# First output-projection tile read directly from the merged buffer, and slot-table construction split into two halves

A Trainium2 kernel in raw Bass, reviewed for correctness before it was run.

## The reference

~~~python
import jax, jax.numpy as jnp
from jax import lax
import numpy as np
D_MODEL = 1024
BATCH = 1
SEQ = 1024
DEPTH = 1
GLA_HEADS = 4
GLA_DK = 64
GLA_DV = 128
GLA_GATE_RANK = 16
GLA_GATE_TAU = 16.0
GLA_CHUNK = 64
DIFF_HEADS = 4
DIFF_DH = 64
DIFF_DV = 2 * DIFF_DH
ROPE_THETA = 500000.0
ROPE_DIM = DIFF_DH // 4
Q_BLOCK = 128
NEG_INF = -1e30
GLA_QK_W = GLA_HEADS * GLA_DK
GLA_V_W = GLA_HEADS * GLA_DV
DIFF_QK_W = DIFF_HEADS * 2 * DIFF_DH
DIFF_V_W = DIFF_HEADS * DIFF_DV
IN_SIZES = (GLA_QK_W, GLA_QK_W, GLA_V_W, GLA_V_W, GLA_GATE_RANK,
            DIFF_QK_W, DIFF_QK_W, DIFF_V_W, D_MODEL, D_MODEL)
D_IN = sum(IN_SIZES)
N_GROUPS = 4
EXPERTS_PER_GROUP = 8
N_EXPERTS = N_GROUPS * EXPERTS_PER_GROUP
TOP_K = 2
D_EXPERT = 512
MOE_BLOCK = 128
NORM_EPS = 1e-6
N_MOD = 6
kernel_name = "hybrid_gla_diffattn_hmoe_block"
def rms_norm(x, gain):
    xf = x.astype(jnp.float32)
    y = xf * lax.rsqrt(jnp.mean(xf * xf, axis=-1, keepdims=True) + NORM_EPS)
    return (y * gain.astype(jnp.float32)).astype(x.dtype)
def rope_tables(positions):
    half = ROPE_DIM // 2
    inv_freq = ROPE_THETA ** (-jnp.arange(half, dtype=jnp.float32) / half)
    ang = positions.astype(jnp.float32)[:, :, None] * inv_freq
    return jnp.cos(ang)[:, :, None, None, :], jnp.sin(ang)[:, :, None, None, :]
def partial_rope(x, cos, sin):
    half = ROPE_DIM // 2
    xr = x[..., :ROPE_DIM].astype(jnp.float32)
    x1, x2 = xr[..., :half], xr[..., half:]
    rot = jnp.concatenate([x1 * cos - x2 * sin, x2 * cos + x1 * sin], axis=-1)
    return jnp.concatenate([rot.astype(x.dtype), x[..., ROPE_DIM:]], axis=-1)
def gla_chunked(q, k, v, log_a):
    B, S, H, _ = q.shape
    N = S // GLA_CHUNK
    def to_chunks(t):
        return t.astype(jnp.float32).reshape(B, N, GLA_CHUNK, H, -1).transpose(0, 3, 1, 2, 4)
    q, k, v, g = to_chunks(q), to_chunks(k), to_chunks(v), to_chunks(log_a)
    b = jnp.cumsum(g, axis=3)
    b_last = b[:, :, :, -1:, :]
    q_in = q * jnp.exp(b)
    k_in = k * jnp.exp(-b)
    causal = jnp.tril(jnp.ones((GLA_CHUNK, GLA_CHUNK), dtype=bool))
    att = jnp.where(causal, jnp.einsum('bhnck,bhnsk->bhncs', q_in, k_in), 0.0)
    o_intra = jnp.einsum('bhncs,bhnsv->bhncv', att, v)
    s_chunk = jnp.einsum('bhnsk,bhnsv->bhnkv', k * jnp.exp(b_last - b), v)
    decay = jnp.exp(b_last[:, :, :, 0, :])
    def step(state, inp):
        d, s_c = inp
        return state * d[..., None] + s_c, state
    init = jnp.zeros((B, H, GLA_DK, GLA_DV), jnp.float32)
    _, s_prev = lax.scan(step, init, (jnp.moveaxis(decay, 2, 0), jnp.moveaxis(s_chunk, 2, 0)))
    s_prev = jnp.moveaxis(s_prev, 0, 2)
    o = o_intra + jnp.einsum('bhnck,bhnkv->bhncv', q_in, s_prev)
    return o.transpose(0, 2, 3, 1, 4).reshape(B, S, H, GLA_DV)
def gla_branch(q, k, v, r, a_lr, alpha_up, alpha_b, out_g):
    B, S, _ = q.shape
    q = q.reshape(B, S, GLA_HEADS, GLA_DK) * (GLA_DK ** -0.5)
    k = k.reshape(B, S, GLA_HEADS, GLA_DK)
    v = v.reshape(B, S, GLA_HEADS, GLA_DV)
    log_a = jax.nn.log_sigmoid((a_lr @ alpha_up + alpha_b).astype(jnp.float32)) / GLA_GATE_TAU
    o = gla_chunked(q, k, v, log_a.reshape(B, S, GLA_HEADS, GLA_DK)).astype(v.dtype)
    o = rms_norm(o, out_g) * jax.nn.silu(r.reshape(B, S, GLA_HEADS, GLA_DV))
    return o.reshape(B, S, GLA_V_W)
def diff_branch(q, k, v, cos, sin, q_g, k_g, lq1, lk1, lq2, lk2, out_g, lambda_init):
    B, S, _ = q.shape
    q = partial_rope(rms_norm(q.reshape(B, S, DIFF_HEADS, 2, DIFF_DH), q_g), cos, sin)
    k = partial_rope(rms_norm(k.reshape(B, S, DIFF_HEADS, 2, DIFF_DH), k_g), cos, sin)
    q = q.transpose(0, 2, 3, 1, 4)
    k = k.transpose(0, 2, 3, 1, 4)
    v = v.reshape(B, S, DIFF_HEADS, DIFF_DV).transpose(0, 2, 1, 3)
    f32 = jnp.float32
    lam = (jnp.exp(jnp.sum(lq1.astype(f32) * lk1.astype(f32)))
           - jnp.exp(jnp.sum(lq2.astype(f32) * lk2.astype(f32))) + lambda_init)
    n_blk = S // Q_BLOCK
    qb = q.reshape(B, DIFF_HEADS, 2, n_blk, Q_BLOCK, DIFF_DH).transpose(3, 0, 1, 2, 4, 5)
    key_idx = jnp.arange(S)
    scale = DIFF_DH ** -0.5
    def one_block(args):
        q_blk, blk = args
        s = jnp.einsum('bhcqd,bhckd->bhcqk', q_blk, k, preferred_element_type=f32) * scale
        q_idx = blk * Q_BLOCK + jnp.arange(Q_BLOCK)
        s = jnp.where(key_idx[None, :] <= q_idx[:, None], s, NEG_INF)
        p = jax.nn.softmax(s, axis=-1)
        a = p[:, :, 0] - lam * p[:, :, 1]
        return jnp.einsum('bhqk,bhkv->bhqv', a.astype(v.dtype), v)
    o = lax.map(one_block, (qb, jnp.arange(n_blk)))
    o = o.transpose(1, 0, 3, 2, 4).reshape(B, S, DIFF_HEADS, DIFF_DV)
    o = rms_norm(o, out_g) * (1.0 - lambda_init)
    return o.reshape(B, S, DIFF_V_W)
def hier_moe(h, w_rg, b_rg, w_re, b_re, w1, w3, w2):
    B, S, D = h.shape
    T = B * S
    xf = h.reshape(T, D)
    p_g = jax.nn.softmax((xf @ w_rg + b_rg).astype(jnp.float32), axis=-1)
    p_top, g_idx = lax.top_k(p_g, 1)
    e_logits = (xf @ w_re + b_re).astype(jnp.float32).reshape(T, N_GROUPS, EXPERTS_PER_GROUP)
    e_in = e_logits[jnp.arange(T), g_idx[:, 0]]
    pe_top, e_loc = lax.top_k(jax.nn.softmax(e_in, axis=-1), TOP_K)
    pe_top = pe_top / jnp.sum(pe_top, axis=-1, keepdims=True)
    weights = p_top * pe_top
    expert_ids = g_idx * EXPERTS_PER_GROUP + e_loc
    A = T * TOP_K
    flat_e = expert_ids.reshape(A)
    flat_tok = jnp.repeat(jnp.arange(T, dtype=jnp.int32), TOP_K)
    flat_w = weights.reshape(A)
    order = jnp.argsort(flat_e)
    sorted_e = flat_e[order]
    counts = jnp.bincount(flat_e, length=N_EXPERTS)
    starts = jnp.cumsum(counts) - counts
    padded = ((counts + MOE_BLOCK - 1) // MOE_BLOCK) * MOE_BLOCK
    pad_ends = jnp.cumsum(padded)
    pad_starts = pad_ends - padded
    dest = pad_starts[sorted_e] + (jnp.arange(A) - starts[sorted_e])
    NB = (A + N_EXPERTS * (MOE_BLOCK - 1) + MOE_BLOCK - 1) // MOE_BLOCK
    P = NB * MOE_BLOCK
    slot_tok = jnp.full((P,), T, jnp.int32).at[dest].set(flat_tok[order])
    slot_w = jnp.zeros((P,), jnp.float32).at[dest].set(flat_w[order])
    block_e = jnp.minimum(jnp.searchsorted(pad_ends, jnp.arange(NB) * MOE_BLOCK, side='right'),
                          N_EXPERTS - 1)
    x_pad = jnp.concatenate([xf, jnp.zeros((1, D), xf.dtype)], axis=0)
    xb = x_pad[slot_tok].reshape(NB, MOE_BLOCK, D)
    def expert_block(args):
        xi, e = args
        return (jax.nn.silu(xi @ w1[e]) * (xi @ w3[e])) @ w2[e]
    yb = lax.map(expert_block, (xb, block_e)).reshape(P, D)
    yb = (yb * slot_w[:, None]).astype(h.dtype)
    out = jnp.zeros((T + 1, D), h.dtype).at[slot_tok].add(yb)[:T]
    return out.reshape(B, S, D)
def setup_inputs(seed: int = 0) -> dict:
    key = jax.random.key(seed)
    ks = jax.random.split(key, 32)
    L, D = DEPTH, D_MODEL
    def nrm(k, shape, scale):
        return jax.random.normal(k, shape, jnp.float32) * scale
    def gain(k, shape):
        return 1.0 + 0.01 * jax.random.normal(k, shape, jnp.float32)
    offsets = jax.random.randint(ks[2], (BATCH, 1), 0, 1024, dtype=jnp.int32)
    return {
        "x": nrm(ks[0], (BATCH, SEQ, D), 1.0),
        "c": nrm(ks[1], (BATCH, D), 1.0),
        "positions": offsets + jnp.arange(SEQ, dtype=jnp.int32)[None, :],
        "ada_w": nrm(ks[3], (L, D, N_MOD * D), D ** -0.5),
        "ada_b": nrm(ks[4], (L, N_MOD * D), 0.02),
        "norm1_g": gain(ks[5], (L, D)),
        "norm2_g": gain(ks[6], (L, D)),
        "w_in": nrm(ks[7], (L, D, D_IN), D ** -0.5),
        "gla_alpha_up": nrm(ks[8], (L, GLA_GATE_RANK, GLA_QK_W), GLA_GATE_RANK ** -0.5),
        "gla_alpha_b": nrm(ks[9], (L, GLA_QK_W), 0.1),
        "gla_out_g": gain(ks[10], (L, GLA_DV)),
        "diff_q_g": gain(ks[11], (L, DIFF_DH)),
        "diff_k_g": gain(ks[12], (L, DIFF_DH)),
        "diff_lq1": nrm(ks[13], (L, DIFF_DH), 0.1),
        "diff_lk1": nrm(ks[14], (L, DIFF_DH), 0.1),
        "diff_lq2": nrm(ks[15], (L, DIFF_DH), 0.1),
        "diff_lk2": nrm(ks[16], (L, DIFF_DH), 0.1),
        "diff_out_g": gain(ks[17], (L, DIFF_DV)),
        "w_branch_a": nrm(ks[18], (L, GLA_V_W, D), GLA_V_W ** -0.5),
        "w_branch_b": nrm(ks[19], (L, DIFF_V_W, D), DIFF_V_W ** -0.5),
        "w_out": nrm(ks[20], (L, D, D), D ** -0.5),
        "router_group_w": nrm(ks[21], (L, D, N_GROUPS), D ** -0.5),
        "router_group_b": nrm(ks[22], (L, N_GROUPS), 0.01),
        "router_expert_w": nrm(ks[23], (L, D, N_EXPERTS), D ** -0.5),
        "router_expert_b": nrm(ks[24], (L, N_EXPERTS), 0.01),
        "expert_w1": nrm(ks[25], (L, N_EXPERTS, D, D_EXPERT), D ** -0.5),
        "expert_w3": nrm(ks[26], (L, N_EXPERTS, D, D_EXPERT), D ** -0.5),
        "expert_w2": nrm(ks[27], (L, N_EXPERTS, D_EXPERT, D), D_EXPERT ** -0.5),
    }
def reference(x, c, positions, ada_w, ada_b, norm1_g, norm2_g, w_in, gla_alpha_up, gla_alpha_b,
              gla_out_g, diff_q_g, diff_k_g, diff_lq1, diff_lk1, diff_lq2, diff_lk2, diff_out_g,
              w_branch_a, w_branch_b, w_out, router_group_w, router_group_b, router_expert_w,
              router_expert_b, expert_w1, expert_w3, expert_w2):
    B, S, D = x.shape
    cos, sin = rope_tables(positions)
    c_act = jax.nn.silu(c)
    split_idx = np.cumsum(IN_SIZES)[:-1].tolist()
    for l in range(DEPTH):
        lambda_init = 0.8 - 0.6 * float(np.exp(-0.3 * l))
        mod = (c_act @ ada_w[l] + ada_b[l]).reshape(B, N_MOD, D)
        shift1, scale1, gate1, shift2, scale2, gate2 = [mod[:, i, None, :] for i in range(N_MOD)]
        h = rms_norm(x, norm1_g[l]) * (1.0 + scale1) + shift1
        u = h @ w_in[l]
        (g_q, g_k, g_v, g_r, g_lr, d_q, d_k, d_v, gate_a, gate_b) = jnp.split(u, split_idx, axis=-1)
        o_a = gla_branch(g_q, g_k, g_v, g_r, g_lr, gla_alpha_up[l], gla_alpha_b[l], gla_out_g[l])
        o_b = diff_branch(d_q, d_k, d_v, cos, sin, diff_q_g[l], diff_k_g[l], diff_lq1[l],
                          diff_lk1[l], diff_lq2[l], diff_lk2[l], diff_out_g[l], lambda_init)
        merged = (jax.nn.sigmoid(gate_a) * (o_a @ w_branch_a[l])
                  + jax.nn.sigmoid(gate_b) * (o_b @ w_branch_b[l]))
        x = x + gate1 * (merged @ w_out[l])
        h2 = rms_norm(x, norm2_g[l]) * (1.0 + scale2) + shift2
        y = hier_moe(h2, router_group_w[l], router_group_b[l], router_expert_w[l],
                     router_expert_b[l], expert_w1[l], expert_w3[l], expert_w2[l])
        x = x + gate2 * y
    return x
_drawn_inputs = setup_inputs
def setup_inputs(seed=0):
    import zlib
    import numpy as np
    out = dict(_drawn_inputs(seed))
    spreads = {}
    factors = {'norm1_g': 3.61,
     'gla_out_g': 28.446,
     'diff_q_g': 8.0,
     'diff_k_g': 8.0,
     'diff_lq1': 5.275,
     'diff_lk1': 8.0,
     'diff_lq2': 5.263,
     'diff_lk2': 6.476,
     'diff_out_g': 145.105,
     'router_group_b': 25.008,
     'router_expert_b': 35.544,
     'norm2_g': 8.0}
    for name, (base, spread) in spreads.items():
        noise = np.random.default_rng([zlib.crc32(name.encode()), seed]).standard_normal(out[name].shape)
        drawn = base * np.exp(spread * noise) if base else spread * noise
        out[name] = __import__('jax').numpy.asarray(drawn.astype(out[name].dtype))
    for name, factor in factors.items():
        out[name] = (out[name] * factor).astype(out[name].dtype)
    return out
~~~

## The kernel before

This version passed the check below.

Parts that the change does not touch are left out, as marked.

~~~python
from contextlib import ExitStack
import numpy as np
import concourse.bass as bass
from concourse import mybir
ALU = mybir.AluOpType
ACT = mybir.ActivationFunctionType
AX = mybir.AxisListType
F32 = mybir.dt.float32
BF16 = mybir.dt.bfloat16
I32 = mybir.dt.int32
U32 = mybir.dt.uint32
ds = bass.ds
P = 128
T = 1024
D = 1024
NT = T // P
KT = D // P
NH = 4
DK = 64
DV = 128
HW = NH * DV
RANK = 16
CH = 64
TAU = 16.0
ROPE = 16
HALF = ROPE // 2
THETA = 500000.0
EPS = 1e-6
LAMBDA_INIT = 0.8 - 0.6 * float(np.exp(-0.3 * 0))
NEG = -1e30
NG, EPG = 4, 8
NE = NG * EPG
DE = 512
NR = NG + NE
MAXOV = (2 * T) // P - 1
NBLK = NE + MAXOV
PAD = 2 * P
O_GQK, O_GV, O_GR, O_GLR = 0, 512, 1024, 1536
O_DQ, O_DK, O_DV, O_GA, O_GB = 1552, 2064, 2576, 3088, 4112
INV_FREQ = [float(f) for f in
            (np.float32(THETA) ** (-np.arange(HALF, dtype=np.float32) / np.float32(HALF)))]
TWO_PI_HI = 6.28125
TWO_PI_LO = float(2 * np.pi - 6.28125)
PI = 3.14159
SEMS = """
# ... lines 46 to 64 left out
N_EARLY = 9
N_SMALL = 14
def build(nc, io, out):
    with ExitStack() as ctx:
        def sb(name, shape, dt=F32):
            return ctx.enter_context(nc.sbuf_tensor(name, shape, dt))
        s = {n: ctx.enter_context(nc.semaphore(n)) for n in SEMS}
# ... lines 72 to 77 left out
        xn_rows = nc.dram_tensor("xn_rows", [T + PAD, D], F32, kind="Internal").ap()
        PS = ctx.enter_context(nc.psum_tensor("PS", [P, 8, 512], F32))
# ... lines 80 to 82 left out
        HT = sb("HT", [P, 8192])
# ... lines 84 to 86 left out
        WK = sb("WK", [P, 4096])
# ... lines 88 to 164 left out
        U = R1[:, :].rearrange("p (t n) -> p t n", t=NT)
# ... lines 166 to 175 left out
        E = R4[:, 2048:6144].rearrange("p (u c n) -> p u c n", u=2, c=2)
# ... lines 177 to 184 left out
        G, EB, ENB, EKD = (R2[:, 2048 * i:2048 * (i + 1)].rearrange("p (t n) -> p t n", t=NT)
# ... lines 186 to 234 left out
        def _(sp_):
# ... lines 236 to 240 left out
            def load_ada(g, j, dynamic):
                if dynamic or g * KT + j >= 4:
                    e.wait_ge(s["ada_done"], g * KT + j - 3)
                e.dma_start(aw[j % 4], ada_v[:, j, ds(g * 2048, 2048)]).then_inc(ada_ld[j % 4], 16)
            e.dma_start(cact[:, 0, :], io["c"].rearrange("(p j) -> p j", j=KT)).then_inc(s["c_ld"], 16)
            load_ada(0, 0, False)
# ... lines 247 to 288 left out
            def load_gw(u, f):
                for k0, nk, src in ((0, 8, w_in_v[:, :, ds(O_GA + f * P, P)]),
                                    (8, 8, w_in_v[:, :, ds(O_GB + f * P, P)]),
                                    (16, 4, io["w_branch_a"].rearrange("(k p) n -> p k n", p=P)[:, :, ds(f * P, P)]),
                                    (20, 4, io["w_branch_b"].rearrange("(k p) n -> p k n", p=P)[:, :, ds(f * P, P)])):
                    e.dma_start(gw[u][:, k0:k0 + nk, :], src).then_inc(gw_ld[u], 16)
            e.wait_ge(s["w_ld"], 16 * 6)
# ... lines 296 to 302 left out
            with e.Fori(2, KT // 2) as i:
                for u in range(2):
                    e.wait_ge(s["g_free"], 2 * (2 * i + u) + 2)
                    load_gw(u, 2 * i + u)
            e.wait_ge(s["oa_norm"], NT)
            e.wait_ge(s["oa_tr"], NT)
            e.dma_start(wout, io["w_out"].rearrange("(k p) n -> p k n", p=P)).then_inc(s["wout_ld"], 16)
            e.dma_start(w2b[0], w2_v[0]).then_inc(w2_ld[0], 16)
            e.wait_ge(s["g_mm"], 2 * KT)
            e.wait_ge(s["g_free"], 4 + 2 * KT)
            for u in range(2):
                e.dma_start(xh[u], x_v[u]).then_inc(xh_ld[u], 16)
# ... lines 315 to 348 left out
            with e.If(n_ov > 0):
                with e.Fori(0, n_ov) as j:
                    ex = e.value_load(ovf[0:1, ds(j, 1)], min_val=0, max_val=NE - 1)
                    e.wait_ge(s["m2_mm"], NE + j + 1)
                    e.dma_start(w13[0][:, 0], w1_v[ex]).then_inc(w13_ld[0], 16)
# ... lines 354 to 360 left out
        def _(e):
# ... lines 362 to 373 left out
            e.affine_select(out=ident[:, :], in_=ident[:, :], compare_op=ALU.not_equal, fill=1.0,
                            base=0, pattern=[[-1, P]], channel_multiplier=1)
            e.affine_select(out=causal_neg[:, :], in_=causal_neg[:, :], compare_op=ALU.is_ge, fill=NEG,
                            base=0, pattern=[[-1, P]], channel_multiplier=1)
            e.affine_select(out=tri[:, :], in_=tri[:, :], compare_op=ALU.is_ge, fill=0.0,
                            base=0, pattern=[[1, P]], channel_multiplier=-1)
            for n in range(NT - 1):
                e.memset(thr128[:, n:n + 1], float(P * (n + 1)))
            e.tensor_copy(iota_e[:, :], iota_i)
            e.tensor_copy(pos_e[:, :], pos_i)
            e.tensor_copy(thr[:, :], iota_i[:, 0:MAXOV]).then_inc(s["mask0"], 1)
            e.wait_ge(s["mask0"], 2)
            e.memset(tri[0:CH, CH:P], 0.0)
            e.memset(blk[0:CH, 0:CH], 1.0 / TAU)
            e.tensor_copy(identb[:, :], ident[:, :]).then_inc(s["mask0"], 1)
            e.wait_ge(s["mask0"], 3)
            e.memset(blk[CH:P, CH:P], 1.0 / TAU).then_inc(s["mask0"], 1)
            e.wait_ge(s["mask0"], 4)
            e.tensor_sub(suf[:, :], blk[:, :], tri[:, :]).then_inc(s["consts_done"], 1)
            e.wait_ge(s["qT_done"], NT)
            e.wait_ge(s["kT_done"], NT)
            def stage_head(h):
                wait_apart(e, (s["scores_ready"], h * NT + 1))
                e.tensor_copy(qs, qT[:, h, :])
                e.tensor_copy(ks, kT[:, h, :]).then_inc(s["head_staged"], 1)
            stage_head(0)
            e.memset(WK[0:32, 2048:3072], 1.0).then_inc(s["alr_ones"], 1)
            with e.Fori(1, NH) as h:
                stage_head(h)
            e.wait_ge(s["dec_mm"], 1)
            e.wait_ge(s["obT_done"], NT)
            e.memset(attS[0], 0.0)
            e.memset(attS[1], 0.0)
            e.memset(S_in[0], 0.0).then_inc(s["gla_zero"], 1)
            e.wait_ge(s["gv_moved"], 1)
            with e.Fori(0, NT // 2) as i:
                for u in range(2):
                    t = 2 * i + u
                    wait_apart(e, (s["gla_o"], t + 1))
                    e.tensor_copy(vcp[u], U[:, t, 1024:1536]).then_inc(s["gla_vcopy"], 1)
            e.wait_ge(s["g_free"], 4 + 2 * KT)
            with e.Fori(0, NT // 2) as i:
                for u in range(2):
                    t = 2 * i + u
                    wait_apart(e, (s["mo_mm"], t + 1))
                    e.tensor_copy(ms[u], mT[:, :, ds(t * P, P)]).then_inc(s["ms_ready"], 1)
            e.wait_ge(s["mo_mm"], 2 + NT)
            e.memset(onesb, 1.0)
            e.memset(before, 1.0)
            e.memset(earlier, 1.0).then_inc(s["mask0"], 1)
            e.wait_ge(s["mask0"], 5)
            e.affine_select(out=before, in_=before, compare_op=ALU.is_gt, fill=0.0,
                            base=0, pattern=[[1, P]], channel_multiplier=-1)
            e.affine_select(out=earlier, in_=earlier, compare_op=ALU.is_gt, fill=0.0,
                            base=0, pattern=[[1, NE], [-1, NE]], channel_multiplier=0).then_inc(s["mask0"], 1)
            e.iota(slot_row_i, pattern=[[1, P]], base=-P, channel_multiplier=0)
            e.iota(pad_tok_i.rearrange("p (b u) -> p b u", u=2), pattern=[[0, NB1 // 2], [P, 2]], base=T, channel_multiplier=1)
            e.iota(starts_i, pattern=[[P, NB1]], base=0, channel_multiplier=0)
            e.iota(tok_i.rearrange("p (k t) -> p k t", k=2), pattern=[[0, 2], [P, NT]], base=0,
                   channel_multiplier=1).then_inc(s["mask0"], 1)
            e.wait_ge(s["mask0"], 7)
            e.tensor_copy(slot_row, slot_row_i)
            e.tensor_copy(pad_tok, pad_tok_i[:, 0:NBLK])
            e.tensor_copy(starts, starts_i)
            e.tensor_copy(tok_col, tok_i).then_inc(s["mask0"], 1)
            e.wait_ge(s["tab_done"], 1)
            for u in range(2):
                e.wait_ge(x1_st[u], 16 * NT // 2)
                e.wait_ge(xn_st[u], 16 + 16 * NT // 2)
            e.wait_ge(s["pad_st"], 64)
            def gather(n, u):
                wait_apart(e, (s["m_tr"], n + 1))
                e.tensor_copy(tig[:, u, :], tab_tok[:, ds(n, 1)]).then_inc(s["tig_ready"], 1)
                wait_apart(e, (s["tig_ready"], n + 1))
                e.indirect_dma_start(xg[u], None, xn_rows,
                                     bass.IndirectOffsetOnAxis(tig[:, u, :], 0)).then_inc(xg_ld[u], 16)
            def scatter(n, u, k):
                if not isinstance(k, int) or k > 0:
                    wait_apart(e, (sc_done[u], 16 * k))
                e.tensor_copy(tis[:, u, :], tab_tok[:, ds(n, 1)]).then_inc(s["tis_ready"], 1)
                wait_apart(e, (s["tis_ready"], n + 1), (s["m_y"], n + 2))
                e.indirect_dma_start(out, bass.IndirectOffsetOnAxis(tis[:, u, :], 0), yb[u], None,
# ... lines 456 to 477 left out
        def _(e):
# ... lines 479 to 543 left out
            def attend(h, between):
# ... lines 545 to 566 left out
                def weigh(i):
                    e.wait_ge(s["aT_done"], h * NT + i + 2)
                    e.wait_ge(s["att_o_done"], h * NT + i + 2)
                    for j in range(i + 1):
                        last = mm(bank(6)[:, 0:DV], attnT[i % 2][:, j * P:(j + 1) * P],
                                  U[:, j, ds(1024 + h * DV, DV)], j == 0, j == i)
                    last.then_inc(s["att_o"], 1)
                scores(0)
# ... lines 575 to 589 left out
            def early_gate(f, x, half, b):
                e.wait_ge(gw_ld[1 - f], 64)
                for k in range(KT):
                    last = mm(bank(b), gw[1 - f][:, 8 * x + k, :], hT[:, k, ds(half * 512, 512)], k == 0, k == KT - 1)
                last.then_inc(s["early_mm"], 1)
            e.wait_ge(s["att_o_done"], 2 + NH * NT)
# ... lines 596 to 678 left out
                    last = mm(bank(b), gw[1 - f][:, k0 + k, :], src[:, k, half * 512:(half + 1) * 512], k == 0, k == 3)
                return last
            e.wait_ge(s["gla_attS"], NT)
            e.wait_ge(s["gla_out_state"], 1 + NT)
            e.wait_ge(s["early_sig"], 8)
            e.wait_ge(s["gla_o_done"], 1 + NT)
            for f in (1, 0):
                for half in range(2):
                    early_branch(f, half, obT, 20, 4 * half + 3 - 2 * f)
            for t in range(NT):
                e.wait_ge(s["oa_norm"], t + 1)
                if t >= 2:
                    e.wait_ge(s["oaT_done"], t - 1)
                for h in range(NH):
                    last = nc.tensor.transpose(bank(4 * (t % 2))[:, h * P:(h + 1) * P],
                                               U[:, t, 1024 + h * P:1024 + (h + 1) * P], ident[:, :])
                last.then_inc(s["oa_tr"], 1)
            e.wait_ge(s["oaT_done"], NT)
            for f in (1, 0):
                for half in range(2):
                    early_branch(f, half, oaT, 16, 4 * half + 2 - 2 * f).then_inc(s["g_mm"], 1)
            with e.Fori(1, KT // 2) as i:
                for u in range(2):
                    e.wait_ge(gw_ld[u], 64 * (i + 1))
                    for half in range(2):
                        e.wait_ge(s["g_free"], 2 * (2 * i + u) + half + 3)
                        tok = slice(half * 512, (half + 1) * 512)
                        for b, (k0, nk, src) in enumerate(((0, 8, hT), (8, 8, hT), (16, 4, oaT), (20, 4, obT))):
                            for k in range(nk):
                                last = mm(bank(4 * half + b), gw[u][:, k0 + k, :], src[:, k, tok],
                                          k == 0, k == nk - 1)
                        last.then_inc(s["g_mm"], 1)
            e.wait_ge(s["wout_ld"], 16)
            e.wait_ge(s["g_free"], 4 + 2 * KT)
            def out_proj(t, u, half):
                if half == 0:
                    e.wait_ge(s["ms_ready"], t + 1)
                    e.wait_ge(s["mo_gated"], t + 1)
                for k in range(KT):
                    last = mm(bank(2 * u + half), ms[u][:, k, :], wout[:, k, half * 512:(half + 1) * 512],
                              k == 0, k == KT - 1)
                if half == 1:
                    last.then_inc(s["mo_mm"], 1)
            def turn_h2(t, u):
                e.wait_ge(s["xn2_ready"], t + 1)
                e.wait_ge(s["h2_evd"], t + 1)
                e.wait_ge(s["h2_eva"], t + 1)
                for k in range(KT):
                    last = nc.tensor.transpose(bank(4 + k // 4)[:, (k % 4) * P:(k % 4 + 1) * P],
                                               xn[u][:, k * P:(k + 1) * P], ident[:, :])
                last.then_inc(s["h2_tr"], 1)
            def route(t, u):
                e.wait_ge(s["h2_evd"], t + 2)
                e.wait_ge(s["h2_eva"], t + 2)
                e.wait_ge(s["rt_done"], t + 1)
                for k in range(KT):
                    last = mm(bank(6)[:, 0:NR], h2T[u][:, k, :], wr[:, k, :], k == 0, k == KT - 1)
                last.then_inc(s["rt_mm"], 1)
            def step(t, u):
                out_proj(t + 1, 1 - u, 0)
                turn_h2(t, u)
                out_proj(t + 1, 1 - u, 1)
                route(t, u)
            out_proj(0, 0, 0)
            out_proj(0, 0, 1)
            with e.Fori(0, NT // 2 - 1) as i:
                for u in range(2):
                    step(2 * i + u, u)
            step(NT - 2, 0)
            turn_h2(NT - 1, 1)
            route(NT - 1, 1)
            e.wait_ge(s["rt_m"], 1)
            e.wait_ge(s["mask0"], 6)
            mm(bank(0)[:, 0:NT * NE], before, choice_b[:, 0:NT, :].rearrange("p t e -> p (t e)"), True, False)
            mm(bank(0)[:, 0:NT * NE], onesb, choice_b[:, NT:2 * NT, :].rearrange("p t e -> p (t e)"), False, True)
            mm(bank(1)[:, 0:NE], onesb, choice_b[:, 2 * NT, :]).then_inc(s["rt_sums_mm"], 1)
            e.wait_ge(s["slots_in"], 1)
            for c in range(2 * NT):
                last = mm(bank(2)[:, 0:3 * NBLK], d1[:, c, :], d2[:, c, :, :].rearrange("p x b -> p (x b)"),
                          c == 0, c == 2 * NT - 1)
            last.then_inc(s["rt_sums_mm"], 1)
            def rows_in(n, u, k):
                e.wait_ge(xg_ld[u], 16 * (k + 1))
                e.wait_ge(s["m_evd"], n + 1)
                e.wait_ge(s["m_eva"], n + 1)
                for j in range(KT):
                    last = nc.tensor.transpose(bank(j // 4)[:, (j % 4) * P:(j % 4 + 1) * P],
                                               xg[u][:, j * P:(j + 1) * P], ident[:, :])
                last.then_inc(s["m_tr"], 1)
            def up(n, u, k):
                e.wait_ge(s["m_evd"], n + 2)
                e.wait_ge(s["m_eva"], n + 2)
                e.wait_ge(w13_ld[u], 32 * (k + 1))
                e.wait_ge(s["m_hh"], n + 1)
                for w in range(2):
                    for j in range(KT):
                        last = mm(bank(2 + w), xT[u][:, j, :], w13[u][:, w, j, :], j == 0, j == KT - 1)
                last.then_inc(s["m1_mm"], 1)
            def turn_hh(n):
                e.wait_ge(s["m_hh"], n + 2)
                e.wait_ge(s["m_hhT"], n + 1)
                for j in range(4):
                    last = nc.tensor.transpose(bank(4)[:, j * P:(j + 1) * P], hh[:, j * P:(j + 1) * P], ident[:, :])
                last.then_inc(s["m2_tr"], 1)
            def down(n, u, k):
                e.wait_ge(s["m_hhT"], n + 2)
                e.wait_ge(w2_ld[u], 16 * (k + 1))
                e.wait_ge(s["m_y"], n + 1)
                for half in range(2):
                    for j in range(4):
                        last = mm(bank(6 + half), hhT[:, j, :], w2b[u][:, j, half * 512:(half + 1) * 512],
                                  j == 0, j == 3)
# ... lines 791 to 817 left out
        def _(e):
            def act(o, i, f, **kw):
                return nc.scalar.activation(o, i, f, **kw)
            for sem, n in ((s["h_eva"], 2), (s["proj_free"], 4), (s["exp_done"], 1), (s["aT_done"], 1), (s["gla_qkT"], 1),
                           (s["gla_o_done"], 1), (s["h2_eva"], 1), (s["m_eva"], 1), (s["m_hhT"], 1), (s["scores_ready"], 1),
                           (s["m2_mm"], 1)):
                e.sem_inc(sem, n)
            e.wait_ge(s["c_ld"], 16)
            act(cact[:, 1, :], cact[:, 0, :], ACT.Exp, scale=-1.0).then_inc(s["cact_e"], 1)
# ... lines 827 to 848 left out
            act(sincos[:, 1].rearrange("p t f -> p (t f)"), ang[:, 2, :], ACT.Sin).then_inc(s["rope_sin"], 1)
            def read_section(n, col):
                for t in range(NT):
                    e.wait_ge(s["proj_mm"], n * NT + t + 1)
                    act(U[:, t, ds(col, HW)], bank(t % 4), ACT.Copy).then_inc(s["proj_free"], 1)
            with e.Fori(0, 2) as n:
                read_section(n, n * HW)
# ... lines 856 to 973 left out
            with e.Fori(4, 2 * KT, 2) as n:
                for half in range(2):
                    e.wait_ge(s["g_mm"], n + half + 1)
                    e.wait_ge(s["g_free"], n + half + 3)
                    act(sig[:, 2 * half, :], bank(4 * half), ACT.Sigmoid)
                    act(sig[:, 2 * half + 1, :], bank(4 * half + 1), ACT.Sigmoid).then_inc(s["g_sig"], 1)
            with e.Fori(0, NT // 2) as i:
                for u in range(2):
# ... lines 982 to 1033 left out
        def _(e):
# ... lines 1035 to 1037 left out
            def tsc(o, a, c1, op0, c2=None, op1=None):
                if op1 is None:
                    return v.tensor_scalar(o, a, c1, None, op0)
                return v.tensor_scalar(o, a, c1, c2, op0, op1)
            def stt(o, a, c, b, op0, op1):
                return v.scalar_tensor_tensor(out=o, in0=a, scalar=c, in1=b, op0=op0, op1=op1)
            def spread(a, shape):
                return a.to_broadcast(shape)
            for sem, n in ((s["h_evd"], 2), (s["qk_sum"], 2), (s["att_a"], 2), (s["att_o"], 2), (s["att_tr"], 2), (s["att_o_done"], 2),
# ... lines 1047 to 1060 left out
            def ada(g, j):
                n = g * KT + j
                e.wait_ge(ada_ld[j % 4], 16 * (2 * g + j // 4 + 1))
                e.wait_ge(s["ada_done"], n)
                stt(acc[:, g, :], aw[j % 4], cact[:, 3, j:j + 1], acc[:, g, :], ALU.mult, ALU.add).then_inc(s["ada_done"], 1)
            e.wait_ge(s["early_ld"], 16 * N_EARLY)
            e.wait_ge(s["fills_done"], 2)
# ... lines 1068 to 1084 left out
            v.tensor_copy(S1[:, :], bank(1)[:, 0:KT])
            stt(A1[:, :], bank(1)[:, KT:2 * KT], 1.0, gcols[:, 0:KT], ALU.add, ALU.mult).then_inc(s["mod1_done"], 1)
            e.wait_ge(s["mod1_done"], 1)
            normalise(0)
# ... lines 1089 to 1099 left out
            e.wait_ge(s["lam_e"], 1)
            tt(lam[:, 5:6], lam[:, 3:4], lam[:, 2:3], ALU.subtract).then_inc(s["lam_done"], 1)
            e.wait_ge(s["lam_done"], 1)
            tsc(lam[:, 4:5], lam[:, 5:6], -LAMBDA_INIT, ALU.add).then_inc(s["lam_done"], 1)
# ... lines 1104 to 1129 left out
            with e.Fori(0, NT // 2) as i:
                for u in range(2):
                    t = 2 * i + u
                    e.wait_ge(s["qk_sq"], t + 1)
                    v.tensor_reduce(ssqk[:, ds(t * 16, 16)], junk[u].rearrange("p (c d) -> p c d", d=DK),
                                    AX.X, ALU.add).then_inc(s["qk_sum"], 1)
            e.wait_ge(s["qk_sd"], 1)
            v.reciprocal(rqk.rearrange("p t c -> p (t c)"), ssqk).then_inc(s["qk_rs"], 1)
# ... lines 1138 to 1142 left out
            with e.Fori(0, NT) as t:
                qk = U[:, t, 0:1024].rearrange("p (c d) -> p c d", d=DK)
                tt(qk, qk, spread(rqk[:, t, :].rearrange("p (c o) -> p c o", o=1), [P, 16, DK]), ALU.mult).then_inc(s["qk_scaled"], 1)
                e.wait_ge(s["qk_scaled"], t + 1)
                tt(pre.rearrange("p (x h d) -> p x h d", x=2, h=8),
                   U[:, t, 0:1024].rearrange("p (x h d) -> p x h d", x=2, h=8)[:, :, :, 0:ROPE],
                   spread(gpre[:, :, :].rearrange("p x (o d) -> p x o d", o=1), [P, 2, 8, ROPE]), ALU.mult).then_inc(s["rope_in"], 1)
                e.wait_ge(s["rope_in"], t + 1)
                cos, sin = (spread(sincos[:, j, t, :].rearrange("p (o f) -> p o f", o=1), [P, 16, HALF]) for j in range(2))
# ... lines 1152 to 1158 left out
            v.tensor_copy(S2[:, :], bank(0)[:, 0:KT])
            stt(A2[:, :], bank(0)[:, KT:2 * KT], 1.0, gcols[:, KT:2 * KT], ALU.add, ALU.mult).then_inc(s["mods_col"], 1)
            e.wait_ge(s["pad_st"], 64)
            for t in range(NT):
# ... lines 1163 to 1167 left out
            with e.Fori(0, NH) as h:
                def row_max(i):
                    e.wait_ge(s["scores_ready"], h * NT + i + 2)
                    v.tensor_reduce(att_mx[:, i % 2, :], score_v[:, :, 0:(i + 1) * P], AX.X, ALU.max).then_inc(s["max_ready"], 1)
                    e.wait_ge(s["max_ready"], h * NT + i + 1)
                    tsc(att_nm[:, i % 2, :], att_mx[:, i % 2, :], -DK ** -0.5, ALU.mult).then_inc(s["nmax_ready"], 1)
# ... lines 1174 to 1185 left out
                def finish(i):
                    e.wait_ge(s["att_o"], h * NT + i + 3)
                    tsc(qT[:, ds(h, 1), i * P:(i + 1) * P].rearrange("p o d -> p (o d)"), bank(6)[:, 0:DV], att_rc[:, i % 2, 0:1], ALU.mult).then_inc(s["att_o_done"], 1)
                row_max(0)
                for i in range(NT):
# ... lines 1191 to 1202 left out
            for t in range(NT):
                tt(o_att[:, :, t, :], o_att[:, :, t, :], spread(rs[:, :, t, :], [P, NH, DV]), ALU.mult).then_inc(s["ob_norm"], 1)
            e.wait_ge(s["z_step"], 3)
            stt(sp, bank(0, 4), 0.0, sp, ALU.min, ALU.subtract).then_inc(s["g_done"], 1)
            e.wait_ge(s["dec_done"], 1)
            e.wait_ge(s["gla_zero"], 1)
# ... lines 1209 to 1213 left out
            def gla_state(t, u):
                v.tensor_copy(dcur[:, u, :], dec[:, ds(t * 4, 4)]).then_inc(s["gla_dec"], 1)
                e.wait_ge(s["gla_dec"], t + 1)
                e.wait_ge(s["gla_sc"], t + 3)
                e.wait_ge(s["gla_out_state"], t + 1)
                for pr in range(2):
                    last = stt(S_mid[u][:, pr, :], S_in[u][:, pr, :], dcur[:, u, 2 * pr:2 * pr + 1],
                               bank(3)[:, pr * DV:(pr + 1) * DV], ALU.mult, ALU.add)
                last.then_inc(s["gla_mid"], 1)
                e.wait_ge(s["gla_mid"], t + 1)
                e.wait_ge(s["gla_o"], t + 2)
                for pr in range(2):
                    last = stt(S_in[1 - u][:, pr, :], S_mid[u][:, pr, :], dcur[:, u, 2 * pr + 1:2 * pr + 2],
                               bank(4)[:, pr * DV:(pr + 1) * DV], ALU.mult, ALU.add)
                last.then_inc(s["gla_out_state"], 1)
# ... lines 1229 to 1245 left out
            with e.Fori(0, NT // 2) as i:
                for u in range(2):
                    e.wait_ge(s["oa_sq"], 2 * i + u + 1)
                    v.tensor_reduce(sso[:, 1, ds((2 * i + u) * NH, NH)], R4[:, HW * u:HW * (u + 1)].rearrange("p (c d) -> p c d", d=DV),
                                    AX.X, ALU.add).then_inc(s["oa_sum"], 1)
            e.wait_ge(s["out_sd"], 2)
            v.reciprocal(sso[:, 1, :], sso[:, 1, :]).then_inc(s["out_rs"], 1)
            e.wait_ge(s["out_rs"], 2)
            e.wait_ge(s["oa_silu"], 1)
            with e.Fori(0, NT) as t:
                o = U[:, t, 1024:1536].rearrange("p (c d) -> p c d", d=DV)
                tt(o, o, spread(sso[:, 1, ds(t * NH, NH)].rearrange("p (c o) -> p c o", o=1), [P, NH, DV]), ALU.mult).then_inc(s["oa_n1"], 1)
                e.wait_ge(s["oa_n1"], t + 1)
                tt(U[:, t, 1024:1536], U[:, t, 1024:1536], U[:, t, 0:HW], ALU.mult).then_inc(s["oa_norm"], 1)
            e.wait_ge(s["oaT_done"], NT)
            e.wait_ge(s["early_sig"], 8)
            for n, (f, half) in enumerate(((1, 0), (1, 1), (0, 0), (0, 1))):
# ... lines 1263 to 1266 left out
                e.wait_ge(s["g_prod"], n + 1)
                tt(mT[:, f, half * 512:(half + 1) * 512], ga, gb, ALU.add).then_inc(s["g_free"], 1)
            with e.Fori(2, KT) as f:
                for half in range(2):
                    n = 2 * f + half
                    e.wait_ge(s["g_sig"], n - 3)
                    for x in range(2):
                        last = tt(sig[:, 2 * half + x, :], sig[:, 2 * half + x, :], bank(4 * half + 2 + x), ALU.mult)
                    last.then_inc(s["g_prod"], 1)
                    e.wait_ge(s["g_prod"], n + 1)
                    tt(mT[:, f, half * 512:(half + 1) * 512], sig[:, 2 * half, :], sig[:, 2 * half + 1, :], ALU.add).then_inc(s["g_free"], 1)
            with e.Fori(0, NT // 2) as i:
                for u in range(2):
                    t = 2 * i + u
                    e.wait_ge(s["mo_mm"], t + 3)
                    e.wait_ge(xn_st[u], 16 * (i + 1))
                    e.wait_ge(s["h2_tr"], t + 1)
# ... lines 1284 to 1301 left out
            def over(a, n):
                return spread(a.rearrange("p (t o) -> p t o", o=1), [P, NT, n])
            def first_max(x, n, m, eq, ids, oh):
                rt(v.tensor_reduce(m, x, AX.X, ALU.max))
                rt(tt(eq, x, over(m, n), ALU.is_equal))
                ids_b = spread(iota_e[:, 0:n].rearrange("p (o e) -> p o e", o=1), [P, NT, n])
                rt(stt(eq, eq, -float(NE), ids_b, ALU.mult, ALU.add))
                rt(v.tensor_reduce(ids, eq, AX.X, ALU.min))
                rt(tt(oh, eq, over(ids, n), ALU.is_equal))
            e.wait_ge(s["rt_done"], 1 + NT)
            lg = logits[:, :, 0:NG]
            le = logits[:, :, NG:NR]
            first_max(lg, NG, gm, eq_g, ids, oh_g)
            tt(rt_gd, lg, over(gm, NG), ALU.subtract).then_inc(s["rt_diff"], 1)
            e.wait_ge(s["rt_exp"], 1)
            rt(v.tensor_reduce(gsum, rt_gd, AX.X, ALU.add))
            rt(v.reciprocal(p_top, gsum))
            rt(tsc(oh_g, oh_g, -1.0, ALU.add, -NEG, ALU.mult))
            rt(tt(le.rearrange("p t (g x) -> p t g x", g=NG), le.rearrange("p t (g x) -> p t g x", g=NG),
                  spread(oh_g.rearrange("p t (g o) -> p t g o", o=1), [P, NT, NG, EPG]), ALU.add))
            first_max(le, NE, m1, eq_e, ids, oh1)
            rt(stt(le, oh1, 2 * NEG, le, ALU.mult, ALU.add))
            first_max(le, NE, m2, eq_e, ids, oh2)
            tt(rt_d[:, 0, :], m2, m1, ALU.subtract).then_inc(s["rt_diff"], 1)
            rt(tt(choice_b[:, 0:NT, :], oh1, oh2, ALU.add))
            rt(v.memset(choice_b[:, NT, :], 0.0))
            for t in range(NT):
                rt(tt(choice_b[:, NT + 1 + t, :], choice_b[:, NT + t, :], choice_b[:, t, :], ALU.add))
            e.sem_inc(s["rt_m"], 1)
            e.wait_ge(s["rt_exp"], 2)
            rt(tsc(gsum, rt_d[:, 1, :], 1.0, ALU.add))
            rt(v.reciprocal(gsum, gsum))
            rt(tt(gsum, gsum, p_top, ALU.mult))
            rt(v.tensor_copy(wts[:, 0:NT], gsum))
            rt(tt(wts[:, NT:2 * NT], gsum, rt_d[:, 1, :], ALU.mult))
            e.wait_ge(s["rt_sums_mm"], 1)
            rt(v.tensor_copy(cnt, bank(1)[:, 0:NE]))
            big = R2[:, 4096:4096 + NE * NE]
            cmp = big[:, 0:NE * (NT - 1)].rearrange("p (x n) -> p x n", n=NT - 1)
            rt(tt(cmp, spread(cnt.rearrange("p (x o) -> p x o", o=1), [P, NE, NT - 1]),
                  spread(thr128[:, :].rearrange("p (o n) -> p o n", o=1), [P, NE, NT - 1]), ALU.is_gt))
            rt(v.tensor_reduce(extra, cmp, AX.X, ALU.add))
            sq = big.rearrange("p (x y) -> p x y", y=NE)
            e.wait_ge(s["mask0"], 6)
            rt(tt(sq, spread(extra.rearrange("p (o y) -> p o y", o=1), [P, NE, NE]), earlier, ALU.mult))
            rt(v.tensor_reduce(ovb, sq, AX.X, ALU.add))
            rt(stt(delta, ovb, float(NE - 1), pos_e[:, :], ALU.add, ALU.subtract))
            rt(tsc(delta, delta, float(P), ALU.mult))
            rank = bank(0)[:, 0:NT * NE].rearrange("p (t x) -> p t x", x=NE)
            rt(tsc(eq_e, rank, float(P), ALU.is_ge))
            rt(tt(eq_e, eq_e, spread(delta.rearrange("p (o x) -> p o x", o=1), [P, NT, NE]), ALU.mult))
            rt(tt(eq_e, eq_e, rank, ALU.add))
            rt(tsc(delta, pos_e[:, :], float(P), ALU.mult))
            rt(tt(eq_e, eq_e, spread(delta.rearrange("p (o x) -> p o x", o=1), [P, NT, NE]), ALU.add))
            for k, oh in enumerate((oh1, oh2)):
                rt(tt(oh, oh, eq_e, ALU.mult))
                rt(v.tensor_reduce(dest[:, k * NT:(k + 1) * NT], oh, AX.X, ALU.add))
            e.wait_ge(s["mask0"], 8)
            rt(tt(past, spread(dest.rearrange("p (c o) -> p c o", o=1), [P, 2 * NT, NB1]),
                  spread(starts.rearrange("p (o b) -> p o b", o=1), [P, 2 * NT, NB1]), ALU.is_ge))
            rt(v.tensor_reduce(past_n, past, AX.X, ALU.add))
            rt(stt(past_n, past_n, -float(P), dest, ALU.mult, ALU.add))
            rt(tt(d1, spread(past_n.rearrange("p (c o) -> p c o", o=1), [P, 2 * NT, P]),
                  spread(slot_row.rearrange("p (o n) -> p o n", o=1), [P, 2 * NT, P]), ALU.is_equal))
            rt(tt(d2[:, :, 2, :], past[:, :, 0:NBLK], past[:, :, 1:NB1], ALU.subtract))
            for x, col in ((0, tok_col), (1, wts[:, :])):
                rt(tt(d2[:, :, x, :], d2[:, :, 2, :], spread(col.rearrange("p (c o) -> p c o", o=1), [P, 2 * NT, NBLK]), ALU.mult))
            e.sem_inc(s["slots_in"], 1)
            e.wait_ge(s["rt_sums_mm"], 2)
            rt(v.tensor_copy(tab_w, bank(2)[:, NBLK:2 * NBLK]))
            rt(tsc(tab_gap, bank(2)[:, 2 * NBLK:3 * NBLK], -1.0, ALU.mult, 1.0, ALU.add))
            rt(tt(tab_gap, tab_gap, pad_tok, ALU.mult))
            rt(tt(tab_tok, tab_gap, bank(2)[:, 0:NBLK], ALU.add))
            e.sem_inc(s["tab_done"], 1)
            rt(tt(ovb, ovb, extra, ALU.add))
            ends = big[:, 0:MAXOV * NE].rearrange("p (j x) -> p j x", x=NE)
            rt(tt(ends, spread(ovb.rearrange("p (o x) -> p o x", o=1), [P, MAXOV, NE]),
                  spread(thr[:, :].rearrange("p (j o) -> p j o", o=1), [P, MAXOV, NE]), ALU.is_le))
            rt(v.tensor_reduce(ovf_f[:, 0:MAXOV], ends, AX.X, ALU.add))
            rt(tsc(ovf_f[:, 0:MAXOV], ovf_f[:, 0:MAXOV], float(NE - 1), ALU.min))
            rt(v.tensor_copy(ovf_f[:, MAXOV:MAXOV + 1], ovb[:, NE - 1:NE]))
            v.tensor_copy(ovf[:, :], ovf_f).then_inc(s["ovf_ready"], 1)
            def rows_read(n, u):
                e.wait_ge(s["m_tr"], n + 3)
                for k in range(4):
                    last = tsc(xT[u][:, k, :], bank(0)[:, k * P:(k + 1) * P],
                               A2[:, k:k + 1], ALU.mult, S2[:, k:k + 1], ALU.add)
                last.then_inc(s["m_evd"], 1)
            def hidden(n):
                e.wait_ge(s["m_silu"], n + 1)
                e.wait_ge(s["m2_tr"], n + 1)
                tt(hh, sg, bank(3), ALU.mult).then_inc(s["m_hh"], 1)
            def weighted(n, u):
                v.tensor_copy(wt[:, u:u + 1], tab_w[:, ds(n, 1)]).then_inc(s["m_wt"], 1)
                e.wait_ge(s["m_wt"], n + 1)
                e.wait_ge(s["m2_mm"], n + 2)
                e.wait_ge(s["tis_ready"], n + 1)
                stt(yb[u], bank(6, 2), wt[:, u:u + 1], gate[:, 1, :], ALU.mult, ALU.mult).then_inc(s["m_y"], 1)
            rows_read(0, 0)
            hidden(0)
            rows_read(1, 1)
# ... lines 1403 to 1418 left out
_INS = ["x", "c", "positions", "ada_w", "ada_b", "norm1_g", "norm2_g", "w_in", "gla_alpha_up", "gla_alpha_b",
# ... lines 1420 to 1422 left out
def kernel(**inputs):
# ... lines 1424 to 1427 left out
    for name in _INS:
        a = np.ascontiguousarray(inputs[name])[0]
        arrays[f"in_{name}"] = a
        io[name] = nc.dram_tensor(f"in_{name}", a.shape, mybir.dt.from_np(a.dtype), kind="ExternalInput").ap()
    out = nc.dram_tensor("out_rows", (T + PAD, D), F32, kind="ExternalOutput").ap()
# ... lines 1433 to 1436 left out
~~~

## The change

The output projection of token tile 0 has a static offset, so it can take its stationary operand straight from `mT`. TensorE then need not wait for the GpSimd copy into `ms[0]`, and it can start once the last sigmoids are read, pausing only before the last feature block. GpSimd stages tiles 1 to 7 as before. In routing, the slot one-hots `d1` and `d2` are built in two halves, one per top-k choice, so the table matmuls over the first half overlap the VectorE work on the second.

~~~diff
--- before.py
+++ after.py
@@ -410,14 +410,16 @@
                 for u in range(2):
                     t = 2 * i + u
                     wait_apart(e, (s["gla_o"], t + 1))
                     e.tensor_copy(vcp[u], U[:, t, 1024:1536]).then_inc(s["gla_vcopy"], 1)
+            def stage_merged(t, u):
+                wait_apart(e, (s["mo_mm"], t + 1))
+                e.tensor_copy(ms[u], mT[:, :, ds(t * P, P)]).then_inc(s["ms_ready"], 1)
             e.wait_ge(s["g_free"], 4 + 2 * KT)
-            with e.Fori(0, NT // 2) as i:
-                for u in range(2):
-                    t = 2 * i + u
-                    wait_apart(e, (s["mo_mm"], t + 1))
-                    e.tensor_copy(ms[u], mT[:, :, ds(t * P, P)]).then_inc(s["ms_ready"], 1)
+            stage_merged(1, 1)
+            with e.Fori(1, NT // 2) as i:
+                for u in range(2):
+                    stage_merged(2 * i + u, u)
             e.wait_ge(s["mo_mm"], 2 + NT)
             e.memset(onesb, 1.0)
             e.memset(before, 1.0)
             e.memset(earlier, 1.0).then_inc(s["mask0"], 1)
@@ -708,12 +710,18 @@
                                 last = mm(bank(4 * half + b), gw[u][:, k0 + k, :], src[:, k, tok],
                                           k == 0, k == nk - 1)
                         last.then_inc(s["g_mm"], 1)
             e.wait_ge(s["wout_ld"], 16)
-            e.wait_ge(s["g_free"], 4 + 2 * KT)
+            e.wait_ge(s["g_sig"], 2 * KT - 4)
+            for half in range(2):
+                for k in range(KT):
+                    if half == 0 and k == KT - 1:
+                        e.wait_ge(s["g_free"], 4 + 2 * KT)
+                    last = mm(bank(half), mT[:, k, 0:P], wout[:, k, half * 512:(half + 1) * 512], k == 0, k == KT - 1)
+            last.then_inc(s["mo_mm"], 1)
             def out_proj(t, u, half):
                 if half == 0:
-                    e.wait_ge(s["ms_ready"], t + 1)
+                    e.wait_ge(s["ms_ready"], t)
                     e.wait_ge(s["mo_gated"], t + 1)
                 for k in range(KT):
                     last = mm(bank(2 * u + half), ms[u][:, k, :], wout[:, k, half * 512:(half + 1) * 512],
                               k == 0, k == KT - 1)
@@ -738,10 +746,8 @@
                 out_proj(t + 1, 1 - u, 0)
                 turn_h2(t, u)
                 out_proj(t + 1, 1 - u, 1)
                 route(t, u)
-            out_proj(0, 0, 0)
-            out_proj(0, 0, 1)
             with e.Fori(0, NT // 2 - 1) as i:
                 for u in range(2):
                     step(2 * i + u, u)
             step(NT - 2, 0)
@@ -751,10 +757,10 @@
             e.wait_ge(s["mask0"], 6)
             mm(bank(0)[:, 0:NT * NE], before, choice_b[:, 0:NT, :].rearrange("p t e -> p (t e)"), True, False)
             mm(bank(0)[:, 0:NT * NE], onesb, choice_b[:, NT:2 * NT, :].rearrange("p t e -> p (t e)"), False, True)
             mm(bank(1)[:, 0:NE], onesb, choice_b[:, 2 * NT, :]).then_inc(s["rt_sums_mm"], 1)
-            e.wait_ge(s["slots_in"], 1)
             for c in range(2 * NT):
+                e.wait_ge(s["slots_in"], c // NT + 1)
                 last = mm(bank(2)[:, 0:3 * NBLK], d1[:, c, :], d2[:, c, :, :].rearrange("p x b -> p (x b)"),
                           c == 0, c == 2 * NT - 1)
             last.then_inc(s["rt_sums_mm"], 1)
             def rows_in(n, u, k):
@@ -1356,18 +1362,21 @@
             for k, oh in enumerate((oh1, oh2)):
                 rt(tt(oh, oh, eq_e, ALU.mult))
                 rt(v.tensor_reduce(dest[:, k * NT:(k + 1) * NT], oh, AX.X, ALU.add))
             e.wait_ge(s["mask0"], 8)
-            rt(tt(past, spread(dest.rearrange("p (c o) -> p c o", o=1), [P, 2 * NT, NB1]),
-                  spread(starts.rearrange("p (o b) -> p o b", o=1), [P, 2 * NT, NB1]), ALU.is_ge))
-            rt(v.tensor_reduce(past_n, past, AX.X, ALU.add))
-            rt(stt(past_n, past_n, -float(P), dest, ALU.mult, ALU.add))
-            rt(tt(d1, spread(past_n.rearrange("p (c o) -> p c o", o=1), [P, 2 * NT, P]),
-                  spread(slot_row.rearrange("p (o n) -> p o n", o=1), [P, 2 * NT, P]), ALU.is_equal))
-            rt(tt(d2[:, :, 2, :], past[:, :, 0:NBLK], past[:, :, 1:NB1], ALU.subtract))
-            for x, col in ((0, tok_col), (1, wts[:, :])):
-                rt(tt(d2[:, :, x, :], d2[:, :, 2, :], spread(col.rearrange("p (c o) -> p c o", o=1), [P, 2 * NT, NBLK]), ALU.mult))
-            e.sem_inc(s["slots_in"], 1)
+            for k in range(2):
+                c = slice(k * NT, (k + 1) * NT)
+                rt(tt(past[:, c], spread(dest[:, c].rearrange("p (c o) -> p c o", o=1), [P, NT, NB1]),
+                      spread(starts.rearrange("p (o b) -> p o b", o=1), [P, NT, NB1]), ALU.is_ge))
+                rt(v.tensor_reduce(past_n[:, c], past[:, c], AX.X, ALU.add))
+                rt(stt(past_n[:, c], past_n[:, c], -float(P), dest[:, c], ALU.mult, ALU.add))
+                tt(d1[:, c], spread(past_n[:, c].rearrange("p (c o) -> p c o", o=1), [P, NT, P]),
+                   spread(slot_row.rearrange("p (o n) -> p o n", o=1), [P, NT, P]), ALU.is_equal)
+                rt(tt(d2[:, c, 2, :], past[:, c, 0:NBLK], past[:, c, 1:NB1], ALU.subtract))
+                for x, col in ((0, tok_col), (1, wts)):
+                    last = tt(d2[:, c, x, :], d2[:, c, 2, :],
+                              spread(col[:, c].rearrange("p (c o) -> p c o", o=1), [P, NT, NBLK]), ALU.mult)
+                last.then_inc(s["slots_in"], 1)
             e.wait_ge(s["rt_sums_mm"], 2)
             rt(v.tensor_copy(tab_w, bank(2)[:, NBLK:2 * NBLK]))
             rt(tsc(tab_gap, bank(2)[:, 2 * NBLK:3 * NBLK], -1.0, ALU.mult, 1.0, ALU.add))
             rt(tt(tab_gap, tab_gap, pad_tok, ALU.mult))
~~~

## The check

The check is the build for the chip, then a run in the instruction-level simulator with its race detector on. The run must end, and the outputs must be finite and agree with the reference within bounds. The ways it can end:

A. it passes
B. a data race: two accesses to the same memory (SBUF, PSUM or DRAM) that nothing orders, a PSUM bank conflict among them
C. a semaphore race: a wait that different increments can meet, or an increment or clear that is not ordered with a wait and can change what the wait sees
D. deadlock or hang: instructions wait on each other for ever, whether the build finds the cycle, the simulator stops, or the run times out
E. NaN or inf turns up in an output or on the way
F. wrong values: finite, but they differ from the reference by more than the check allows
G. a read of memory that was never written or still holds another tile's data, or an access out of bounds
H. the build refuses the kernel: no space, an operand or instruction that the hardware rules do not allow, or a check of the builder such as low-precision accumulation
I. the chip stops the program with an error

## The review, before the run

**PSUM banks 0 and 1 under the early projection.** The gate loop puts its four products in banks `4 * half + b`. ScalarE reads banks 0, 1, 4 and 5 for the sigmoids. VectorE reads `bank(4 * half + 2 + x)`, that is 2, 3, 6 and 7. The ScalarE loop `Fori(4, 2 * KT, 2)` runs six trips of two, so `g_sig` ends at 12, and the new wait is `2 * KT - 4` = 12. VectorE's own wait `n - 3`, starting at 1, confirms there is no preset. At 12 nothing reads banks 0 and 1 any more. VectorE may still read 2, 3, 6 and 7, which are other banks. Safe.

**`mT` read before the final `g_free`.** `g_free` is preset to 4 and gains 4 early and 12 loop increments, ending at 20. TensorE's last gate trip (i=3, u=1, half=1) already waited for `2 * 7 + 1 + 3` = 18. That is 14 real increments, so features 0 to 6 are written in both halves. The new code reads `mT[:, k, 0:P]` for k = 0 to 6 first. It waits for 20 before k = 7 of half 0, so feature 7 is covered for both halves. The open accumulation group in bank 0 is not disturbed, because the queue is in order and nothing else touches that bank.

**Later banks.** `out_proj(1, …)` writes banks 2 and 3 after the wait for 20, so VectorE's last gate reads are finished. Dropping the `mo_gated >= 1` wait for tile 0 is harmless if `mo_gated` carries the usual two-slot preset, and bank safety comes from `g_sig` anyway.

**`ms_ready` and `mo_mm`.** GpSimd stages t = 1, then 2 to 7, making seven increments. Stage t is increment number t, and TensorE waits `ms_ready >= t` for t = 1 to 7. Parity is kept: odd tiles use `ms[1]`, and `step(t, u)` reads `ms[1 - u]`. Reuse of `ms[u]` still waits `mo_mm >= t + 1` over a preset of 2, so tile t-2 has finished. `mo_mm` still gains eight increments, so `2 + NT` is reached.

**Values and types.** `wout` arrives by a non-casting queue from fp32, so the staged operand must be fp32. `mT` is most likely the same type, which makes the direct read equal to the copy.

**Slot halves.** Each k works on `c = slice(k * NT, (k + 1) * NT)`. The shapes `[P, 8, NB1]`, `[P, 8, P]` and `[P, 8, NBLK]` agree. `past`, `past_n` and the slot-2 plane of `d2` keep `rt`, so every read after write on VectorE is still fenced. The writes that lost `rt` (`d1` and the two products) have no VectorE reader. The increment sits on the last product, and earlier VectorE writes complete before it. The kernel already relies on this with `last.then_inc(s["m_evd"], 1)`.

**TensorE against the second half.** For c = 0 to 7 it waits for 1, and for c = 8 to 15 it waits for 2. The second half starts 8·3·NBLK elements into `d2` and 8·128 into `d1`, so concurrent reads and writes are disjoint. Bank 2 has no reader until `rt_sums_mm >= 2`. VectorE's reads of `rank` and `cnt` use banks 0 and 1 and come earlier. `wts[:, c]` and `tok_col[:, c]` both index to access patterns.

**Least trust.** The weak spot is what the omitted lines hold. A hidden wait for `ms_ready >= NT` would now hang, since the count stops at 7. A hidden overlay of `dest` or `past_n` on `d1` or `d2` would break, because the second half of those inputs is now read after the first half of `d1` and `d2` is written. Both are unlikely: the visible end-of-phase waits use `mo_mm`, and those operands are tiny.

Chances: A 0.86, B 0.04, C 0.01, D 0.04, E 0.01, F 0.02, G 0.01, H 0.01, I 0.00.

Forecast: A.

## The result

The version passed the check.

## Which parts matter

Each of these was run through the same check:

- the change without its part at lines 414 to 419 (from `e.wait_ge(s["g_free"], 4 + 2 * KT)`) of the kernel before: failed with a data race ("RaceCondition: Single-core race (core 0) / READ(R4) without proper synchronization with prior op WRITE(R4) which is Pool instruction #56, but this READ is only synchronized with Pool instructions through #55. / Prior Instruction I-582 :  PL TensorCopy out=[dt.float32@R4_set+7168:[[8192, 128], [1, 1024]]] in=[dt.float32@R2_set:R[Pool_tmp_587][[8192, 128], [1024, 8], [1, 128]]]  update:S[ms_ready]++1")
- the change without its part at lines 712 to 715 (from `e.wait_ge(s["g_free"], 4 + 2 * KT)`) of the kernel before: deadlocked ("DeadlockException: Deadlock detected! / simulate(): machine quiescent with 5 timeline(s) still parked — deadlock: /   core 0 I-2447: parked on SemWait { wait: SyncWait { sync_type: semaphore, id: 209, ant_name: Some("ms_ready"), wait_mode: sem_ge_reg, wait_value: None, wait_reg: Some("PE_tmp_2444") }, receive_overhead_ns: 12 }")
- the change without its part at lines 755 to 757 (from `e.wait_ge(s["slots_in"], 1)`) of the kernel before: failed with a data race ("RaceCondition: Single-core race (core 0) / WRITE(WK) without proper synchronization with prior op READ(WK) which is PE instruction #1985, but this WRITE is only synchronized with PE instructions through #1976. / Prior Instruction I-2625 :  PE Matmult out=[dt.float32@PS_set+1024:[[4096, 128], [1, 141]]] in=[dt.float32@R2_set+6248:[[8192, 128], [1, 141]], dt.float32@WK_set+3072:[[4096, 128], [1, 128]]] start_tensor_calc=False stop_tensor_calc=False tile_size=(128, 128) tile_position=(0, 0) ")

## Why

**Staging and its counter.** GpSimd now stages tiles 1 to 7 with `stage_merged(1, 1)` and `Fori(1, NT // 2)`. The copy for tile t is therefore increment t of `ms_ready`, and TensorE waits with `e.wait_ge(s["ms_ready"], t)`. The two sides had to move together.

With the GpSimd side left as it was, tile 0's copy is the first increment again. `out_proj(1, 1, 0)` then waits for 1, which tile 0's copy already meets, and reads `ms[1]` one copy early. The run failed with a race on R4 against a Pool copy that carries `update:S[ms_ready]++1`: #56, where the reader was ordered only through #55.

**The direct projection also feeds a counter.** `last.then_inc(s["mo_mm"], 1)` supplies tile 0's increment. The run without lines 712 to 715 removed that and also restored the wait for `t + 1`. By count, assuming the preset of 2 that `e.wait_ge(s["mo_mm"], 2 + NT)` implies, GpSimd copies tile 1 (`ms_ready` = 1) and then waits for `mo_mm` 3 before tile 2. In TensorE's code, the wait in `out_proj(1, 1, 0)` comes before the matmuls that would raise `mo_mm`. TensorE waits there for `ms_ready` 2, which only tile 2's copy would give. The tool shows a wait on `ms_ready` parked with a PE register as its value, which fits. This run does not test the direct matmuls or the wait value separately.

**Banks 0 and 1.** ScalarE's loop `Fori(4, 2 * KT, 2)` makes 12 `g_sig` increments, and TensorE waits for `2 * KT - 4` = 12. The last reads of banks 0 and 1 belong to increment 11, so 12 is enough and 10 would not be. VectorE may still be reading banks 2, 3, 6 and 7. The wait for `g_free` 20 comes before anything writes those. No run tests either wait on its own.

**`mT`.** TensorE's last gate trip waited for `g_free` 2·7 + 1 + 3 = 18. With the preset of 4 that is 14 real increments, so features 0 to 6 are complete. Feature 7 follows the wait for 20, placed at `if half == 0 and k == KT - 1`. Moving that wait below the loop would leave the read of feature 7 unordered with its write (not run).

The first run's message shows the staging copy going from float32 in R2 to float32 in R4, so reading `mT` directly does not change the operand's type. Routing later writes R2 through `big`. Before that, VectorE has waited `mo_mm >= t + 3` for every tile, so all projections are done.

**The split tables.** Each half adds one to `slots_in`, and TensorE waits for `c // NT + 1` before each matmul. With the old single wait for 1, the run reported a VectorE-side hazard: a write to WK not ordered with an earlier matmul's read.

The printed matmul reads WK+3072 with a 128-wide stationary operand. `d1` takes 16·128 = 2048 of WK's 4096 columns, so it starts at 2048 or lower, and the matmul has c of at least 8. The numbers agree: if #1976 is the `bank(1)` matmul that raises `rt_sums_mm`, #1977 to #1984 are c = 0 to 7 and #1985 is c = 8. TensorE had run on into the second half before VectorE wrote it.

Keeping the single `sem_inc` beside the new waits would park TensorE at c = 8 (not run).

**Not settled.** The presets of `g_free`, `mo_mm` and `mo_gated`, `rt`, `wait_apart` and the buffer layout are left out above. Removing the two `out_proj(0, …)` calls and splitting the VectorE code were not tested on their own. No timing is shown, so the gain is unknown.

## On a chip

The `d1` write and the first product carry no semaphore of their own, so TensorE relies on the increment of a later VectorE instruction. The Trainium skill's "VectorE: DVE Perf Modes" says the drain between VectorE instructions is not a data-visibility fence, but the reads it measures are by the engine that wrote; nothing shown measures this cross-engine case on a chip.

## The review in hindsight

The review was right, and the deciding steps were counts. "Stage t is increment number t, and TensorE waits `ms_ready >= t` for t = 1 to 7" names the pairing that the first two runs break from either side. "For c = 0 to 7 it waits for 1, and for c = 8 to 15 it waits for 2" names the one that the third run breaks.

The bank and feature counts, 12 for `g_sig` and 18 then 20 for `g_free`, hold when worked again. The review left the type of `mT` at "most likely the same type", and a tool message later showed float32 on both sides of the copy. The places it trusted least depended on lines left out above, and it said so. There is no real flaw.

## What to carry to other kernels

When one item leaves a producer's sequence, renumber both ends: the increment that each later item makes and the value that each consumer waits for. Also check every counter the long path raised: either the shortcut still raises it, as with `mo_mm` here, or its waits are renumbered, as with `ms_ready`. Reverting one side here gave a race, and reverting the other together with the direct projection gave a deadlock. When one completion signal is split into pieces, the consumer's wait must cover the piece it reads, because the old single wait lets it run on into data not yet written.
